# A change to a kernel

A Trainium2 kernel in raw Bass. Each change is traced through the code before it is run; then its result is given, and at the end why.

## The inputs

From the reference program:

~~~python
D_MODEL = 1024
BATCH = 1
SEQ = 256
DEPTH = 2
CHUNK = 64
GDN_HEADS = 8
GDN_DK = 128
GDN_DV = 128
GDN_CONV = 4
GDN_QK = GDN_HEADS * GDN_DK
GDN_V = GDN_HEADS * GDN_DV
GDN_IN = 2 * GDN_QK + 2 * GDN_V + 2 * GDN_HEADS
GDN_DT_MIN = 1e-3
GDN_DT_MAX = 1e-1
S5_GROUP = 16
S5_GROUPS = D_MODEL // S5_GROUP
S5_STATE = 64
S5_DT_MIN = 1e-3
S5_DT_MAX = 1e-1
D_FF = 11 * D_MODEL // 4
N_EXPERTS = 8
TOP_K = 2
D_FF_EXPERT = D_FF // 2
N_EVEN = (DEPTH + 1) // 2
N_ODD = DEPTH // 2
ALPHA = (2 * DEPTH) ** 0.25
BETA_INIT = (8 * DEPTH) ** -0.25
LN_EPS = 1e-5
NORM_EPS = 1e-6
DEPTH_2 = 1
PLE_DIM = 256
CONV_WIDTH = D_MODEL // 2
CONV_HEADS = 8
CONV_K = 3
SGU_WIDTH = D_MODEL // 2
SGU_HEADS = 8
SGU_HEAD_DIM = SGU_WIDTH // SGU_HEADS
CHUNK_2 = 128
MIX_WIDTH = CONV_WIDTH + SGU_WIDTH
IN_PROJ_WIDTH = 3 * CONV_WIDTH + 2 * SGU_WIDTH
N_GROUPS = 4
EXPERTS_PER_GROUP = 8
TOP_K_INNER = 2
D_EXPERT = D_MODEL // 2
EPS = 1e-6
_drawn_inputs = setup_inputs
def setup_inputs(seed=0):
    out = dict(first_inputs(seed))
    for name, value in second_inputs(seed + 1).items():
        if name != "x":
            out[name + "_2"] = value
    return out
def setup_inputs(seed=0):
    import zlib
    import numpy as np
    out = dict(_drawn_inputs(seed))
    spreads = {}
    factors = {'gdn_norm_g': 2.873,
     's5_lam_re': 8.0,
     's5_b_re': 3.083,
     's5_c_re': 3.142,
     'moe_b_router': 8.0,
     'g_sgu_2': 3.185,
     'b_group_2': 6.615,
     'b_router_2': 3.582,
     'g_ple_2': 7.891}
    for name, (base, spread) in spreads.items():
        noise = np.random.default_rng([zlib.crc32(name.encode()), seed]).standard_normal(out[name].shape)
        drawn = base * np.exp(spread * noise) if base else spread * noise
        out[name] = jnp.asarray(drawn.astype(out[name].dtype))
    for name, factor in factors.items():
        out[name] = (out[name] * factor).astype(out[name].dtype)
    return out
~~~

## The kernel

This version passes the check below. Parts that the changes do not touch are left out, as marked.

~~~python
from contextlib import ExitStack
from typing import NamedTuple
import numpy as np
import concourse.bass as bass
from concourse import mybir
F32 = mybir.dt.float32
F32R = mybir.dt.float32r
I32 = mybir.dt.int32
U32 = mybir.dt.uint32
ALU = mybir.AluOpType
ACT = mybir.ActivationFunctionType
AX = mybir.AxisListType
P = 128
SEQ, D = 256, 1024
HALVES, DC = SEQ // P, D // P
HEADS, CHUNK = 8, 64
# ... lines 17 to 34 left out
UNIT = 4096
RING = 3
# ... lines 37 to 45 left out
        self.sem, self.n = sem, 0
# ... lines 47 to 50 left out
def program(nc, I, out, upto="all"):
    ctx = ExitStack()
    with ctx:
# ... lines 54 to 56 left out
        def sem(name):
            if name not in sems:
                sems[name] = ctx.enter_context(nc.semaphore(name))
            return sems[name]
        xres = sb("xres", [P, HALVES, D])
# ... lines 62 to 72 left out
        bank = [psum[:, i, :] for i in range(8)]
# ... lines 74 to 91 left out
        rstd = cs(HALVES, 1)
# ... lines 93 to 122 left out
        ring_r = sb("ring_r", [P, RING, UNIT], F32R)
        xT_r = sb("xT_r", [P, DC, SEQ], F32R)
# ... lines 125 to 143 left out
        ple_low = rounded("ple_low", 0, DC, SEQ)
# ... lines 145 to 169 left out
        x1_high = xT_r.rearrange("p k t -> p (k t)").rearrange("p (h d) -> p h d", h=HALVES)
# ... lines 171 to 182 left out
        def mm(o, lhsT, rhs, start=True, stop=True, **kw):
            return nc.tensor.matmul(o, lhsT, rhs, start=start, stop=stop, **kw)
        TSTAGE = {0: 0, 1: 1, 2: 2, 4: 3, 5: 4, 6: 5}
        D_S5IN, D_GLU, D_WIN2, D_WOUT2, D_PLE, D_END = 0, 8, 24, 44, 52, 60
        WOUT2_ORDER = ((0, 0), (0, 1), (1, 0), (1, 1), (0, 2), (0, 3), (1, 2), (1, 3))
        def dn_place(p):
# ... lines 189 to 194 left out
            if p < D_PLE:
                j, i = WOUT2_ORDER[p - D_WOUT2]
                return U_WOUT2 + j, i
            return U_PLE + 1 + (p - D_PLE) // 4, p % 4
        def dn_columns(p):
            return p < D_GLU or D_WIN2 <= p < D_WIN2 + 12
        def dn_piece(tile, p):
            u, i = dn_place(p)
            if p < D_GLU:
                return tile[:, u % RING, D * i:D * (i + 1)].rearrange("p (k n) -> p k n", k=DC)
            w = tile[:, u % RING, :].rearrange("p (k n) -> p k n", k=DC)
            return w[:, :, i * P:(i + 1) * P] if dn_columns(p) else w[:, 2 * i:2 * i + 2, :]
        def dn_buffer(p):
            t = s5_in_high if p < D_GLU else glu_high if p < D_WIN2 else mix_high if p < D_PLE else ple_high
            return t[:, p % 3, :].rearrange("p (k n) -> p k n", k=DC if dn_columns(p) else 2)
        def dn_high(act, p):
            if p < 3:
                act.wait_ge(sem(f"piece_loaded{p}"), 32)
            else:
                unit_ready(act, dn_place(p)[0])
            if p >= 3:
                act.wait_ge(sem("dense_used"), p - 2)
            act.activation(dn_buffer(p), dn_piece(ring, p), ACT.Copy).then_inc(sem("dense_high"), 1)
        def dn_low(v, p):
            v.wait_ge(sem("dense_high"), p + 1)
            v.tensor_tensor(dn_piece(ring_r, p), dn_piece(ring, p), dn_buffer(p).bitcast(F32), ALU.subtract)\
             .then_inc(sem("dense_low"), 1)
        def dn_columns_tensor(pe, p, o, xh, xlo):
            pe.wait_ge(sem("dense_low"), p + 1)
            wh_, wl_ = dn_buffer(p), dn_piece(ring_r, p)
            for k in range(DC):
                mm(o, wh_[:, k, :], xh[:, k, :], k == 0, False)
                mm(o, wl_[:, k, :], xh[:, k, :], False, False)
                ins = mm(o, wh_[:, k, :], xlo[:, k, :], False, k == DC - 1)
            ins.then_inc(sem("dense_used"), 1)
        def dn_rows_tensor(pe, p, o, xh, xlo):
            pe.wait_ge(sem("dense_low"), p + 1)
            i = dn_place(p)[1]
            wh_, wl_ = dn_buffer(p), dn_piece(ring_r, p)
            for h in range(HALVES):
                t = slice(h * P, (h + 1) * P)
                for k in range(2):
                    kk = 2 * i + k
                    mm(o[h], xh[:, kk, t], wh_[:, k, :], kk == 0, False)
                    mm(o[h], xlo[:, kk, t], wh_[:, k, :], False, False)
                    ins = mm(o[h], xh[:, kk, t], wl_[:, k, :], False, kk == DC - 1)
            ins.then_inc(sem("dense_used"), 1)
# ... lines 242 to 256 left out
            v.reciprocal(rtmp[:, h, :], rtmp[:, h, :]).then_inc(sem("var_inv"), 1)
        def rows_at(n):
            return 4 * ROWS_WRITTEN.index(n)
        def norm_half(v, n, y, xn, h):
            if n < 4:
                quarters = (slice(0, 512), slice(512, 1024))
                if h == 0:
                    v.wait_ge(sem("lnp_loaded"), 32 * (n + 1))
                for f in quarters:
                    ins = v.scalar_tensor_tensor(xn[:, h, f], y[:, h, f], mv[:, h, 0:1], lnp[:, 0, f], ALU.subtract, ALU.mult)
                dve_link(v, ins)
                v.wait_ge(sem("rstd_ready"), 2 * n + h + 1)
                for f in quarters:
                    v.scalar_tensor_tensor(xn[:, h, f], xn[:, h, f], rstd[:, h, :], lnp[:, 1, f], ALU.mult, ALU.add)\
                     .then_inc(sem("rows_normed"), 1)
                return
            v.wait_ge(sem("rstd_ready"), 2 * n + h + 1)
            if n < 7:
                v.tensor_scalar(xn[:, h, :], y[:, h, :], rstd[:, h, :], None, ALU.mult).then_inc(sem("rows_normed"), 2)
            else:
                v.scalar_tensor_tensor(xn[:, h, :], y[:, h, :], rstd[:, h, :], lnp[:, 0, :], ALU.mult, ALU.mult)\
                 .then_inc(sem("rows_normed"), 2)
        def norm_vector(v, n, y, xn):
            for h in range(HALVES):
                norm_half(v, n, y, xn, h)
            v.wait_ge(sem("rows_normed"), rows_at(n) + 4)
        def norm_scalar(act, n):
            for h in range(HALVES):
                norm_root(act, n, h)
        def norm_root(act, n, h):
            act.wait_ge(sem("var_inv"), 2 * n + h + 1)
            act.activation(rstd[:, h, :], rtmp[:, h, :], ACT.Sqrt).then_inc(sem("rstd_ready"), 1)
        def turn_bank(n, h, q):
            return bank[2 * h + q if n < 2 else 4 + 2 * h + q]
        def turn_half(pe, n, xn, h):
            for q in range(2):
                rows = max(m for m in ROWS_WRITTEN if m <= n)
                pe.wait_ge(sem("rows_normed"), rows_at(rows) + 2 * h + (q + 1 if rows < 4 else 2))
                for c in range(4):
                    ins = pe.transpose(turn_bank(n, h, q)[:, c * P:(c + 1) * P],
                                       xn[:, h, (4 * q + c) * P:(4 * q + c + 1) * P], ident)
                ins.then_inc(sem("turned"), 1)
        def turn_tensor(pe, n, xn):
            t = TSTAGE[n]
            for h in range(HALVES):
                if n > 0 or h > 0:
                    turn_half(pe, n, xn, h)
# ... lines 304 to 333 left out
        S = cw(HEADS, P)
# ... lines 335 to 383 left out
        def gd_low(v, s):
            v.wait_ge(sem("gdn_high"), 1 + s + 1)
            v.tensor_tensor(gd_piece(ring_r, s), gd_piece(ring, s), gd_buffer(s).bitcast(F32), ALU.subtract)\
# ... lines 387 to 407 left out
        def gdn_tensor(pe):
            for c in range(QKV):
# ... lines 410 to 412 left out
                wh_, wl_, o = gd_buffer(c), gd_piece(ring_r, c), bank[c % 4][:, 0:SEQ]
                for k in range(DC):
                    mm(o, wh_[:, k, :], gxh[:, k, :], k == 0, False)
                    mm(o, wl_[:, k, :], gxh[:, k, :], False, False)
                    ins = mm(o, wh_[:, k, :], gxl[:, k, :], False, k == DC - 1)
# ... lines 418 to 422 left out
            def z_piece(j, i):
                s = QKV + 4 * j + i
                gd_split(pe, s)
                wh_, wl_ = gd_buffer(s), gd_piece(ring_r, s)
                for h in range(HALVES):
                    o, t = bank[4 + 2 * j + h][:, :], slice(h * P, (h + 1) * P)
                    for k in range(2):
                        kk = 2 * i + k
                        mm(o, gxh[:, kk, t], wh_[:, k, :], kk == 0, False)
                        mm(o, gxl[:, kk, t], wh_[:, k, :], False, False)
                        ins = mm(o, gxh[:, kk, t], wl_[:, k, :], False, kk == DC - 1)
# ... lines 434 to 448 left out
            for G in range(NGRP):
# ... lines 450 to 463 left out
                for i in range(HD):
                    for c, r in enumerate(CH):
                        kk = kT[:, h0 + i, h * P + CHUNK * c:h * P + CHUNK * (c + 1)]
                        mm(bank_own(4 + G % 2)[r, i, :], kk, kk)
# ... lines 468 to 586 left out
            turn_half(pe, 0, xres, 0)
            projected(1, 1)
            awake(10, 4)
        def gdn_scalar(act):
# ... lines 591 to 595 left out
            for c in range(QKV + 3):
                if c < QKV:
                    act.wait_ge(sem("qkv_ps"), c + 1)
                    act.activation(qkvT[:, c, :], bank[c % 4][:, 0:SEQ], ACT.Copy, scale=conv_w[:, c, TAPS - 1:TAPS])\
# ... lines 600 to 609 left out
            act.activation(beta[:, :, :], ba[:, :, 0:HEADS], ACT.Exp, scale=-1.0).then_inc(sem("gates_act"), 1)
            act_link(act, act.activation(sp_a[:, :, :], sp_a[:, :, :], ACT.Exp, scale=-1.0))
# ... lines 612 to 630 left out
            def rows_scaled(G):
                h, h0 = G // 2, HD * (G % 2)
                act.wait_ge(sem("krows_ps"), G + 1)
                for dst, by in ((kd, kd_s), (kbg, kbg_s)):
                    for i in range(HD):
                        act.activation(dst[:, HD * G + i, :], bank[0][:, i * P:(i + 1) * P], ACT.Copy, scale=by[:, h, h0 + i:h0 + i + 1])
                act.wait_ge(sem("vrows_ps"), G + 1)
                for i in range(HD):
                    ins = act.activation(vb[:, HD * G + i, :], bank[1][:, i * P:(i + 1) * P], ACT.Copy, scale=beta[:, h, h0 + i:h0 + i + 1])
# ... lines 640 to 681 left out
            for h in range(HALVES):
                norm_root(act, 0, h)
                turn_half_evacuate(act, 0, None, xT_r, h)
        def gdn_vector(v):
# ... lines 686 to 853 left out
            def x_low(h):
                for q in range(2):
                    o = (slice(None), slice(4 * q, 4 * q + 4), slice(h * P, (h + 1) * P))
                    v.wait_ge(sem("xT_ready"), 2 * h + q + 1)
                    v.tensor_tensor(xl[o], bank3(2 * h + q), xT_r[o].bitcast(F32), ALU.subtract).then_inc(sem("xl_ready"), 1)
            for h in range(HALVES):
                for j in range(2):
# ... lines 861 to 863 left out
                    xs = xres[:, h, 512 * j:512 * j + 512]
                    ins = v.scalar_tensor_tensor(xs, xs, ALPHA, bank[4 + 2 * j + h][:, :], ALU.mult, ALU.add)
                    norm_stats(v, 0, xres, h, j, ins)
                norm_half(v, 0, xres, xres, h)
# ... lines 868 to 874 left out
        def load_norm(eng, n):
            eng.dma_start(lnp[:, 0, :], I["ln_rows"][n, 0]).then_inc(sem("lnp_loaded"), 16)
            eng.dma_start(lnp[:, 1, :], I["ln_rows"][n, 1]).then_inc(sem("lnp_loaded"), 16)
# ... lines 878 to 940 left out
        def ffn_tensor(pe):
            for s, (kind, b, c) in enumerate(FF_ORDER[:FF_LAST]):
                pe.wait_ge(sem("ffn_split"), s + 1)
                wh_, wl_ = ff_buffer(s), ff_piece(ring_r, s)
                f = ff_chunk(b, c)
                if kind == "d":
                    pe.wait_ge(sem("ffn_hid"), f + 1)
                    hh, hl = ff_hh[:, f % 3, :], ff_hl[:, f % 3, :]
                    for h in range(HALVES):
                        t = slice(h * P, (h + 1) * P)
                        for j in range(2):
                            n = slice(512 * j, 512 * j + 512)
                            o = bank[2 * h + j][:, :]
                            mm(o, hh[:, t], wh_[:, n], f == 0, False)
                            mm(o, hl[:, t], wh_[:, n], False, False)
                            ins = mm(o, hh[:, t], wl_[:, n], False, f == NCH - 1)
                else:
# ... lines 958 to 960 left out
                    for k in range(DC):
                        mm(o, wh_[:, k, :], xT_r[:, k, :], k == 0, False)
                        mm(o, wl_[:, k, :], xT_r[:, k, :], False, False)
                        ins = mm(o, wh_[:, k, :], xl[:, k, :], False, k == DC - 1)
                ins.then_inc(sem("ffn_used"), 1)
            for h in range(HALVES):
                t = slice(h * P, (h + 1) * P)
                for s in range(FF_LAST, FF_PIECES):
# ... lines 969 to 972 left out
                    wh_, wl_, hh, hl = ff_buffer(s), ff_piece(ring_r, s), ff_hh[:, f % 3, :], ff_hl[:, f % 3, :]
                    for j in range(2):
                        n = slice(512 * j, 512 * j + 512)
                        o = bank[2 * h + j][:, :]
                        mm(o, hh[:, t], wh_[:, n], False, False)
                        mm(o, hl[:, t], wh_[:, n], False, False)
                        ins = mm(o, hh[:, t], wl_[:, n], False, f == NCH - 1)
                ins.then_inc(sem("ffn_used"), 1)
        def ffn_scalar(act):
            for s in range(FF_PIECES + 5):
# ... lines 983 to 1004 left out
                for i, at_ in enumerate((26, 29, 33, 37)):
                    if at_ <= s < at_ + 2:
# ... lines 1007 to 1009 left out
                        for g2 in range(2):
                            act.activation(bt[:, :, plane, S5_STATE * g2:S5_STATE * (g2 + 1)], t[:, :, :], ACT.Copy,
                                           scale=half_mask[:, g2:g2 + 1]).then_inc(sem("s5_masked"), 1)
# ... lines 1013 to 1015 left out
                if s == 8:
                    act.wait_ge(sem("s5_args"), 2)
                    act.activation(sn, th, ACT.Sin).then_inc(sem("s5_polar"), 1)
                    act.activation(t0, th, ACT.Sin, scale=0.5).then_inc(sem("s5_polar"), 1)
            assert FF_PIECES % 3 == 0
            for p in range(3):
                dn_high(act, D_S5IN + p)
            norm_scalar(act, 1)
            turn_evacuate(act, 1, None, xT_r)
# ... lines 1025 to 1030 left out
        def ffn_vector(v):
            for s in range(FF_PIECES + 5):
# ... lines 1033 to 1037 left out
                if s < FF_PIECES:
                    v.wait_ge(sem("ffn_high"), s + 1)
                    v.tensor_tensor(ff_piece(ring_r, s), ff_piece(ring, s), ff_buffer(s).bitcast(F32), ALU.subtract)\
# ... lines 1041 to 1047 left out
            for p in range(2):
                dn_low(v, D_S5IN + p)
            for h in range(HALVES):
                v.wait_ge(sem("ffn_used"), FF_LAST + h + 1)
                for j in range(2):
                    xs = xres[:, h, 512 * j:512 * j + 512]
                    ins = v.scalar_tensor_tensor(xs, xs, ALPHA, bank[2 * h + j][:, :], ALU.mult, ALU.add)
                    norm_stats(v, 1, xres, h, j, ins)
            norm_vector(v, 1, xres, xres)
            for h in range(HALVES):
                for q in range(2):
                    o = (slice(None), slice(4 * q, 4 * q + 4), slice(h * P, (h + 1) * P))
                    v.wait_ge(sem("xT_ready"), 4 + 2 * h + q + 1)
                    v.tensor_tensor(s5_x_low[o], bank3(2 * h + q), xT_r[o].bitcast(F32), ALU.subtract)\
                     .then_inc(sem("xl_ready"), 1)
            dn_low(v, D_S5IN + 2)
# ... lines 1064 to 1226 left out
        def s5_tensor(pe):
            def projected(c):
                if c >= 2:
                    pe.wait_ge(sem("s5_u_done"), c - 1)
                dn_columns_tensor(pe, D_S5IN + c, bank[c % 2][:, 0:SEQ], xT_r, s5_x_low)
# ... lines 1232 to 1279 left out
            def turned(h, q):
                pe.wait_ge(sem("glu_summed"), 2 * q + h + 1)
                for c in range(4):
                    ins = pe.transpose(bank[2 * q + h][:, c * P:(c + 1) * P],
                                       xres[:, h, 512 * q + c * P:512 * q + (c + 1) * P], ident)
# ... lines 1285 to 1291 left out
            def last_rows(h):
                t = slice(h * P, (h + 1) * P)
                for i in range(1, 4):
                    p = D_GLU + 12 + i
                    if h == 0:
                        pe.wait_ge(sem("dense_low"), p + 1)
                    wh_, wl_ = dn_buffer(p), dn_piece(ring_r, p)
                    for k in range(2):
                        kk = 2 * i + k
                        mm(bank[6 + h][:, :], xT_r[:, kk, t], wh_[:, k, :], False, False)
                        mm(bank[6 + h][:, :], hid_low[:, kk, t], wh_[:, k, :], False, False)
                        ins = mm(bank[6 + h][:, :], xT_r[:, kk, t], wl_[:, k, :], False, kk == DC - 1)
                ins.then_inc(sem("dense_used"), 1 + h)
            pe.wait_ge(sem("s5_gelu"), 2 * DC)
            pe.wait_ge(sem("ln_scaled"), 2)
            for j in range(4):
                for i in range(4 if j < 3 else 1):
                    pe.wait_ge(sem("hid_split"), 2 * i + 2)
                    dn_rows_tensor(pe, D_GLU + 4 * j + i, (bank[2 * j][:, :], bank[2 * j + 1][:, :]), xT_r, hid_low)
# ... lines 1311 to 1321 left out
        def s5_scalar(act):
# ... lines 1323 to 1333 left out
            for c in range(DC):
# ... lines 1335 to 1341 left out
                if c + 3 < DC:
                    dn_high(act, D_S5IN + c + 3)
                act.wait_ge(sem("dense_used"), D_S5IN + c + 1)
                act.activation(uT[:, c, :], bank[c % 2][:, 0:SEQ], ACT.Copy).then_inc(sem("s5_u_done"), 1)
            for q in range(DC):
                if q == DC - 1:
                    act.wait_ge(sem("s5_in_ps"), DC)
                    for i in range(3):
                        dn_high(act, D_GLU + i)
# ... lines 1351 to 1354 left out
                act.activation(xT_r[:, q, :], y, ACT.Gelu).then_inc(sem("s5_gelu"), 1)
                act.activation(s5_hid[:, q, :], y, ACT.Gelu).then_inc(sem("s5_gelu"), 1)
            load_norm(act, 2)
            for p in range(D_GLU + 3, D_GLU + 8):
                dn_high(act, p)
            def gate(j, h):
                act.wait_ge(sem("dense_used"), D_GLU + (8, 14 + 2 * h)[j])
                if j > 0:
                    act.wait_ge(sem("glu_done"), h + 1)
                act.activation(glu_s[:, h, :], bank[4 * j + 2 + h][:, :], ACT.Sigmoid).then_inc(sem("glu_sig"), 1)
# ... lines 1365 to 1367 left out
            for p in range(D_GLU + 8, D_GLU + 11):
                dn_high(act, p)
            gate(0, 0)
            gate(0, 1)
            for p in range(D_GLU + 11, D_WIN2):
                dn_high(act, p)
            split_high(act, 0, 0)
            gate(1, 0)
            evacuated(0, 0)
            evacuated(1, 0)
            gate(1, 1)
            evacuated(0, 1)
            norm_root(act, 2, 0)
            evacuated(1, 1)
            norm_root(act, 2, 1)
# ... lines 1383 to 1395 left out
        def s5_vector(v):
# ... lines 1397 to 1430 left out
            dn_low(v, D_S5IN + 3)
# ... lines 1432 to 1435 left out
            for q in range(DC + 2):
                if q < DC:
                    turned_in(q)
                for c in (2 * q + 4, 2 * q + 5):
                    if c < DC:
                        dn_low(v, D_S5IN + c)
# ... lines 1442 to 1451 left out
            dn_low(v, D_GLU)
            v.tensor_scalar(sums_ln[:, 0, :], bank[0][:, 0:EXPERTS], -1.0, None, ALU.mult)
            v.tensor_tensor(sums_ln[:, 1, :], bank[0][:, EXPERTS:2 * EXPERTS], b_r1, ALU.add).then_inc(sem("ln_scaled"), 1)
            dn_low(v, D_GLU + 1)
            hid_split(v, DC - 1)
            for p in range(D_GLU + 2, D_GLU + 11):
                dn_low(v, p)
            def summed(j, h):
# ... lines 1460 to 1462 left out
                xs = xres[:, h, 512 * j:512 * j + 512]
                v.scalar_tensor_tensor(xs, xs, ALPHA, glu_t, ALU.mult, ALU.add).then_inc(sem("glu_summed"), 1)
            def moments(j, h):
                v.wait_ge(sem("glu_summed"), 2 * j + h + 1)
                ins = v.bn_stats(stats[:, h, j, :], xres[:, h, 512 * j:512 * j + 512])
                if j == 1:
                    row_moments(v, 2, h, ins)
            for h in range(HALVES):
                summed(0, h)
                moments(0, h)
                for p in ((D_GLU + 11, D_GLU + 12), (D_GLU + 13, D_GLU + 14, D_GLU + 15))[h]:
                    dn_low(v, p)
# ... lines 1475 to 1477 left out
            v.wait_ge(sem("lnp_loaded"), 32 * 3)
# ... lines 1479 to 1482 left out
        def centre(v, h, q):
            f = slice(512 * q, 512 * q + 512)
            ins = v.scalar_tensor_tensor(centred[:, h, f], xres[:, h, f], mv[:, h, 0:1], lnp[:, 0, f], ALU.subtract, ALU.mult)
            if q == 1:
                dve_link(v, ins)
        def scale_rows(v, h):
            v.wait_ge(sem("rstd_ready"), 2 * 2 + h + 1)
            for q in range(2):
                f = slice(512 * q, 512 * q + 512)
                v.scalar_tensor_tensor(xres[:, h, f], centred[:, h, f], rstd[:, h, :], lnp[:, 1, f], ALU.mult, ALU.add)\
                 .then_inc(sem("rows_normed"), 1)
        def hid_split(v, z):
            v.wait_ge(sem("s5_gelu"), 2 * z + 2)
            v.tensor_tensor(hid_low[:, z, :], s5_hid[:, z, :], xT_r[:, z, :].bitcast(F32), ALU.subtract)\
# ... lines 1497 to 1510 left out
        xn = ew(HALVES, D)
        emb = ew(HALVES, D)
# ... lines 1513 to 1634 left out
        def moe1_tensor(pe):
# ... lines 1636 to 1660 left out
            def up(e, name, o):
                n = FF_BLOCKS[int(name[1])] * P
                slots = slice(P * (e % 2), P * (e % 2) + P)
                for ab in range(2):
                    i = 2 * M1_STREAM.index(name) + ab
                    pe.wait_ge(sem("m1_split"), NH * e + i + 1)
                    for k in range(DC // 2):
                        kk = DC // 2 * ab + k
                        ins = three(o[:, 0:n], xeh[:, kk, slots], xel[:, kk, slots], half_home(e, i), slice(n * k, n * k + n),
                                    kk == 0, kk == DC - 1)
# ... lines 1671 to 1756 left out
        def moe1_scalar(act):
# ... lines 1758 to 1765 left out
            def outputs(e):
                if e < EXPERTS:
                    act.wait_ge(ped, M1_PE[e - 1, "d2b"])
                for i in range(2):
                    if e == EXPERTS:
                        act.wait_ge(ped, M1_PE[LAST_EXPERT, ("d2a", "d2b")[i]])
                    act.activation(OUT_HIGH[(e - 1) % 2][:, 512 * i:512 * i + 512], bank[4 + i][:, :], ACT.Copy,
                                   scale=gate_slot[:, (e - 1) % 2:(e - 1) % 2 + 1]).then_inc(step, 1)
# ... lines 1774 to 1786 left out
            for h in range(HALVES):
                act.wait_ge(sem("rows_normed"), rows_at(2) + 2 * h + 2)
                act.activation(x1_high[:, h, :], xres[:, h, :], ACT.Copy).then_inc(sem("rows_high"), 1)
# ... lines 1790 to 1836 left out
        def moe1_vector(v):
# ... lines 1838 to 1840 left out
            def low_rows(h):
                v.wait_ge(sem("rows_high"), h + 1)
                v.tensor_tensor(x1_low[:, h, :], xres[:, h, :], x1_high[:, h, :].bitcast(F32), ALU.subtract)\
# ... lines 1844 to 1848 left out
            for h in range(HALVES):
                v.wait_ge(sem("rstd_ready"), 2 * 2 + h + 1)
                ins = v.scalar_tensor_tensor(lgE[:, h, :], lg[:, h, 0:EXPERTS], rstd[:, h, :], sums_ln[:, 1, :], ALU.mult, ALU.add)
# ... lines 1852 to 1879 left out
            def combined(e, *parts):
                for i in parts:
                    v.wait_ge(ped, M1_PE[e, f"c{i}"])
                    xs = xres[:, i // 2, 512 * (i % 2):512 * (i % 2) + 512]
# ... lines 1884 to 1955 left out
        def residual_vector(v, n, alpha):
            for h in range(HALVES):
                for j in range(2):
                    f = slice(512 * j, 512 * j + 512)
                    ins = v.scalar_tensor_tensor(xres[:, h, f], xres[:, h, f], alpha, yacc[:, h, f], ALU.mult, ALU.add)
                    norm_stats(v, n, xres, h, j, ins)
# ... lines 1962 to 2130 left out
        def moe2_scalar(act):
            act.wait_ge(sem("logits_ps"), 2 * HALVES)
            for h in range(HALVES):
                act.wait_ge(sem("rstd_ready"), 2 * 5 + h + 1)
                act.activation(x6_high[:, h, :], xres[:, h, :], ACT.Copy, scale=rstd[:, h, :]).then_inc(sem("rows_high"), 1)
# ... lines 2136 to 2142 left out
            def gathered(g, i):
                act.wait_ge(ped, M2_PE[g, f"x{i}"])
                for c in range(2):
                    q = 2 * i + c
                    ins = act.activation(xe_packs[q // 4][:, q % 4, :], packs_bank(i, g < 0)[:, 2 * P * c:2 * P * (c + 1)], ACT.Copy,
                                         scale=g_cols[:, 1, q:q + 1])
                ins.then_inc(step, 1)
            def outputs(g):
# ... lines 2151 to 2153 left out
                for i in range(2):
                    if g == PACKS:
                        act.wait_ge(ped, M2_PE[LAST_PACK, ("d1", "d3")[i]])
                    act.activation(out_even[:, 0, 512 * i:512 * i + 512], bank[4 + i][:, :], ACT.Copy,
                                   scale=gate_slot[:, (g - 1) % 2:(g - 1) % 2 + 1]).then_inc(step, 1)
# ... lines 2159 to 2180 left out
        def moe2_vector(v):
            for h in range(HALVES):
                logits = bank[2 + h][:, 0:GROUPS2 + EXPERTS2]
                v.wait_ge(sem("logits_ps"), HALVES + h + 1)
                v.wait_ge(sem("rstd_ready"), 2 * 5 + h + 1)
                if h == 0:
                    v.memset(lgE[:, :, GROUPS2:8], -3.0e38)
                v.scalar_tensor_tensor(lgE[:, h, 0:GROUPS2], logits[:, 0:GROUPS2], rstd[:, h, :], b_r2[:, 0:GROUPS2],
                                       ALU.mult, ALU.add)
                ins = v.scalar_tensor_tensor(lg[:, h, 0:GROUPS2 + EXPERTS2], logits, rstd[:, h, :], b_r2, ALU.mult, ALU.add)
# ... lines 2191 to 2205 left out
            for h in range(HALVES):
                v.wait_ge(sem("rows_high"), HALVES + h + 1)
                v.scalar_tensor_tensor(x6_low[:, h, :], xres[:, h, :], rstd[:, h, :], x6_high[:, h, :].bitcast(F32),
# ... lines 2209 to 2227 left out
            def combined(g):
                for i in range(4) if g < PACKS else (0, 2, 1, 3):
                    v.wait_ge(ped, M2_PE[g, f"c{i}"])
                    xs = xres[:, i // 2, 512 * (i % 2):512 * (i % 2) + 512]
# ... lines 2232 to 2266 left out
        OVER_SUM = (xres, xres, xres)
# ... lines 2268 to 2343 left out
        def overflow_scalar(act, n):
            nb = len(OVER_BLOCKS[n])
            step = sem(f"over_step{n}")
            with act.If(over_flag(act, n) == 1):
                with act.Fori(0, OVER_EXPERTS[n]) as it:
                    over_wait(act, n, it, 2)
                    for c in range(DC):
# ... lines 2351 to 2353 left out
                        else:
                            act.activation(xeT[:, c, :], src, ACT.Copy, scale=g_cols[:, 1, c:c + 1])
# ... lines 2356 to 2366 left out
        def overflow_vector(v, n, flag=None):
            nb = len(OVER_BLOCKS[n])
            step = sem(f"over_step{n}")
            rank, gate = ((mask1, comb1), (mask2, comb2), (mask2, comb2))[n]
            with v.If((over_flag(v, n) if flag is None else flag) == 1):
                v.tensor_scalar(iota_over, iota, float(OVER_FIRST[n] + 1), None, ALU.add).then_inc(step, 1)
                with v.Fori(0, OVER_EXPERTS[n]) as it:
                    over_wait(v, n, it, 0)
                    for h in range(HALVES):
                        v.tensor_scalar(sel[:, h, :], iota_over, rank[:, h, it].unsqueeze(1), None, ALU.is_equal)
                    for h in range(HALVES):
                        ins = v.tensor_scalar(selg[:, h, :], iota_over, rank[:, h, it].unsqueeze(1), gate[:, h, it].unsqueeze(1),
                                              ALU.is_equal, ALU.mult)
                    ins.then_inc(step, 1)
                    for b, nch in enumerate(OVER_BLOCKS[n]):
                        over_wait(v, n, it, 5 + 6 * b)
                        v.tensor_tensor(e_hid[:, 0:nch * P], e_silu[0][:, 0:nch * P], bank[1][:, 0:nch * P], ALU.mult)\
                         .then_inc(step, 1)
                        over_wait(v, n, it, 7 + 6 * b)
                        v.tensor_copy(e_hidT[:, 0:nch, :], bank3(2)[:, 0:nch, :]).then_inc(step, 1)
                    over_wait(v, n, it, 5 + 6 * nb)
                    for i in range(4):
                        y = OVER_SUM[n][:, i // 2, 512 * (i % 2):512 * (i % 2) + 512]
                        ins = v.tensor_tensor(y, y, bank[i][:, :], ALU.add)
                    ins.then_inc(step, 1)
                over_wait(v, n, OVER_EXPERTS[n], 0)
                if n == 1:
                    overflow_vector(v, 2)
        mw = Carver(work, moe_end, WORK)
        NC2 = CW // P
        zT = mw(NC2, SEQ + CONV2_TAPS - 1)
        cT = mw(NC2, SEQ)
        ycT = mw(NC2, SEQ)
        ug = mw(HALVES, CW)
        vg = mw(HALVES, CW)
        wsT = mw(SGU_HEADS, P)
        g_sgu = mw(CW)
        r_diag = mw(HALVES, P)
        r_cols, r_cols2 = mw(SEQ), mw(SEQ)
        vst = mw(HALVES, 6)
        vmv = mw(HALVES, 2)
        vrs = mw(HALVES, 1)
        SD = CW // SGU_HEADS
        w_ple = work[:, X2_AT:X2_AT + 2 * D].rearrange("p (k n) -> p k n", k=2)
        pT = front[:, PT_AT:].rearrange("p (k t) -> p k t", k=2)
        ple_whole = work[:, 0:DC * SEQ].rearrange("p (k t) -> p k t", k=DC)
# ... lines 2413 to 2419 stand in the diff
            for h in range(HALVES):
                for q in range(2):
                    o = (slice(None), slice(4 * q, 4 * q + 4), slice(h * P, (h + 1) * P))
                    act.wait_ge(sem("xT_ready"), 4 * t + 2 * h + q + 1)
                    act.activation(xT_r[o], x2_whole[o], ACT.Copy).then_inc(sem("x_rounded"), 1)
        def x2_split(v, n, *halves):
            m = 0 if n == 4 else 1
            for h in halves or range(HALVES):
                for q in range(2):
                    o = (slice(None), slice(4 * q, 4 * q + 4), slice(h * P, (h + 1) * P))
                    v.wait_ge(sem("x_rounded"), 10 * m + 2 * h + q + 1)
                    v.tensor_tensor(x2_low[o], x2_whole[o], xT_r[o].bitcast(F32), ALU.subtract).then_inc(sem("x_split"), 1)
        def mix2_tensor(pe):
            pe.wait_ge(sem("x_split"), 4)
            for j in range(3):
                for c in range(NC2):
                    dn_columns_tensor(pe, D_WIN2 + NC2 * j + c, bank[2 * j + c // 2][:, SEQ * (c % 2):SEQ * (c % 2) + SEQ],
                                      xT_r, x2_low)
                if j == 0:
                    pe.wait_ge(sem("mix2_operand"), HALVES)
                    for h in range(HALVES):
                        ins = mm(bank[6][:, h * P:(h + 1) * P], ones, r_diag[:, h, :])
                    ins.then_inc(sem("side_ps"), 1)
            for j in range(2):
                if j == 1:
                    pe.wait_ge(sem("c_done"), NC2)
                o = tuple(bank[6 + h if j == 0 else h][:, :] for h in range(HALVES))
                if j == 0:
                    pe.wait_ge(sem("side_kept"), 2)
                for i in range(4):
                    dn_rows_tensor(pe, D_WIN2 + 12 + 4 * j + i, o, xT_r, x2_low)
            def mixed():
                pe.wait_ge(sem("z2_done"), NC2)
                pe.wait_ge(sem("mix2_operand"), HALVES + 1)
                for h in range(HALVES):
                    pe.wait_ge(sem("v_normed"), h + 1)
                    for e in range(SGU_HEADS):
                        ins = mm(bank[2 + h][:, SD * e:SD * (e + 1)], wsT[:, e, :], vg[:, h, SD * e:SD * (e + 1)])
                    ins.then_inc(sem("mixed_ps"), 1)
            def gates_turned():
                pe.wait_ge(sem("gelu2_done"), 2 * HALVES)
                for h in range(HALVES):
                    pe.wait_ge(sem("ysgu_done"), h + 1)
                    for c in range(NC2):
# ... lines 2464 to 2466 left out
            for p, (j, i) in enumerate(WOUT2_ORDER):
# ... lines 2468 to 2474 left out
                if p < 6:
                    dn_rows_tensor(pe, D_WOUT2 + p, (bank[4 + 2 * j][:, :], bank[5 + 2 * j][:, :]), y2_high, y2_low)
            def last_rows(h):
                t = slice(h * P, (h + 1) * P)
                for p in (6, 7):
                    if h == 0:
                        pe.wait_ge(sem("dense_low"), D_WOUT2 + p + 1)
                    wh_, wl_, i = dn_buffer(D_WOUT2 + p), dn_piece(ring_r, D_WOUT2 + p), WOUT2_ORDER[p][1]
                    for k in range(2):
                        kk = 2 * i + k
                        mm(bank[6 + h][:, :], y2_high[:, kk, t], wh_[:, k, :], False, False)
                        mm(bank[6 + h][:, :], y2_low[:, kk, t], wh_[:, k, :], False, False)
                        ins = mm(bank[6 + h][:, :], y2_high[:, kk, t], wl_[:, k, :], False, kk == DC - 1)
                ins.then_inc(sem("dense_used"), 1)
            def turned(h, q):
                pe.wait_ge(sem("rows_normed"), rows_at(5) + 2 * q + h + 1)
                for c in range(4):
                    ins = pe.transpose(bank[4 + 2 * q + h][:, c * P:(c + 1) * P],
                                       xres[:, h, 512 * q + c * P:512 * q + (c + 1) * P], ident)
# ... lines 2494 to 2516 left out
        def mix2_scalar(act):
            mix2_loads(act)
            for c in range(NC2):
                dn_high(act, D_WIN2 + 3 + c)
                if c == 0:
                    norm_scalar(act, 4)
                act.wait_ge(sem("dense_used"), D_WIN2 + 2 * (c // 2) + 2)
                act.activation(cT[:, c, :], bank[c // 2][:, SEQ * (c % 2):SEQ * (c % 2) + SEQ], ACT.Copy).then_inc(sem("c_done"), 1)
            for p in range(D_WIN2 + 7, D_WIN2 + 17):
                dn_high(act, p)
# ... lines 2527 to 2529 left out
            dn_high(act, D_WIN2 + 17)
            dn_high(act, D_WIN2 + 18)
            for j in range(2):
                for h in range(HALVES):
                    act.wait_ge(sem("dense_used"), D_WIN2 + 16 + 4 * j)
                    act.activation((ug, vg)[j][:, h, :], bank[6 + h if j == 0 else h][:, :], ACT.Gelu_apprx_tanh,
                                   scale=rstd[:, h, :]).then_inc(sem("gelu2_done"), 1)
                if j == 0:
                    for p in (D_WIN2 + 19, D_WOUT2, D_WOUT2 + 1):
                        dn_high(act, p)
# ... lines 2540 to 2542 left out
            for p in range(D_WOUT2 + 2, D_WOUT2 + 6):
                dn_high(act, p)
# ... lines 2545 to 2547 left out
            for p in range(D_WOUT2 + 6, D_PLE):
                dn_high(act, p)
            norm_scalar(act, 5)
        def mix2_vector(v):
            for h in range(HALVES):
                row_sums(v, 4, xres, h)
            dn_low(v, D_WIN2 + 3)
            for h in range(HALVES):
                v.wait_ge(sem("rstd_ready"), 2 * 4 + h + 1)
                v.tensor_scalar(r_diag[:, h, :], ident, rstd[:, h, :], None, ALU.mult).then_inc(sem("mix2_operand"), 1)
# ... lines 2558 to 2560 left out
            for p in range(D_WIN2 + 4, D_WIN2 + 8):
                dn_low(v, p)
# ... lines 2563 to 2566 left out
            for c in range(NC2):
                dn_low(v, D_WIN2 + 8 + c)
# ... lines 2569 to 2571 left out
                v.wait_ge(sem("dense_used"), D_WIN2 + NC2 + 2 * (c // 2) + 2)
# ... lines 2573 to 2575 left out
            for c in range(NC2):
                dn_low(v, D_WIN2 + 12 + c)
# ... lines 2578 to 2582 left out
                v.wait_ge(sem("dense_used"), D_WIN2 + 2 * NC2 + 2 * (c // 2) + 2)
                v.tensor_tensor(ycT[:, c, :], ycT[:, c, :], bank[4 + c // 2][:, SEQ * (c % 2):SEQ * (c % 2) + SEQ], ALU.mult)\
                 .then_inc(sem("conv2_done"), 1)
            dn_low(v, D_WIN2 + 16)
# ... lines 2587 to 2589 left out
            for p in (D_WIN2 + 17, D_WIN2 + 18, D_WIN2 + 19, D_WOUT2, D_WOUT2 + 1):
                dn_low(v, p)
# ... lines 2592 to 2601 left out
            dn_low(v, D_WOUT2 + 2)
            for h in range(HALVES):
# ... lines 2604 to 2606 left out
                v.tensor_tensor(vg[:, h, :], vg[:, h, :], ug[:, h, :], ALU.mult).then_inc(sem("ysgu_done"), 1)
            for p in range(D_WOUT2 + 3, D_WOUT2 + 6):
                dn_low(v, p)
# ... lines 2610 to 2613 left out
            for p in range(D_WOUT2 + 6, D_PLE):
                dn_low(v, p)
            def summed(h, j):
                v.wait_ge(sem("dense_used"), D_WOUT2 + 6 + (h + 1) * j)
                xs = xres[:, h, 512 * j:512 * j + 512]
                v.tensor_tensor(xs, xs, bank[4 + 2 * j + h][:, :], ALU.add).then_inc(sem("rows_normed"), 1)
            def moments(h, j):
                v.wait_ge(sem("rows_normed"), rows_at(5) + 2 * j + h + 1)
                return v.bn_stats(stats[:, h, j, :], xres[:, h, 512 * j:512 * j + 512])
# ... lines 2623 to 2630 left out
            summed(0, 1)
            row_moments(v, 5, 0, moments(0, 1))
            evacuated(0, 0)
            evacuated(1, 0)
            summed(1, 1)
            evacuated(0, 1)
            ins = moments(1, 1)
            evacuated(1, 1)
            row_moments(v, 5, 1, ins)
        def late_loads(act):
            act.dma_start(lnp[:, 0, :], I["g_final"]).then_inc(sem("lnp_loaded"), 16)
        def emb_tensor(pe, j, h):
            pe.wait_ge(sem("p_loaded"), 32)
            for k in range(2):
                ins = mm(bank[4 + h][:, :], pT[:, k, h * P:(h + 1) * P], w_ple[:, k, 512 * j:512 * j + 512], k == 0, k == 1)
            ins.then_inc(sem("side_ps"), 1)
        def emb_scalar(act, j, h):
            act.wait_ge(sem("side_ps"), 1 + 2 * j + h + 1)
            act.activation(emb[:, h, 512 * j:512 * j + 512], bank[4 + h][:, :], ACT.Copy).then_inc(sem("side_kept"), 1)
        QUARTERS = (0, 2, 1, 3)
        def quarter(t, i):
            return t[:, 4 * (i % 2):4 * (i % 2) + 4, P * (i // 2):P * (i // 2) + P]
        def sums_tensor(pe):
            for i in QUARTERS:
                pe.wait_ge(sem("m2_dve"), M2_DVE[PACKS, f"c{i}"])
                for c in range(4):
                    ins = pe.transpose(combine_bank(i)[:, c * P:(c + 1) * P],
                                       xres[:, i // 2, 512 * (i % 2) + c * P:512 * (i % 2) + (c + 1) * P], ident)
                ins.then_inc(sem("turned"), 1)
            awake(12, 0)
        def sums_evacuate(v):
            for m, i in enumerate(QUARTERS):
                v.wait_ge(sem("turned"), 4 * TSTAGE[6] + m + 1)
                v.tensor_tensor(quarter(ple_whole, i), combine_bank(i).rearrange("p (c t) -> p c t", c=4),
                                bc(g_cols[:, 2, 4 * (i % 2):4 * (i % 2) + 4], 2, P), ALU.mult).then_inc(sem("xT_ready"), 1)
        def sums_round(act):
            for m, i in enumerate(QUARTERS):
                act.wait_ge(sem("xT_ready"), 4 * TSTAGE[6] + m + 1)
                act.activation(quarter(xT_r, i), quarter(ple_whole, i), ACT.Copy).then_inc(sem("x_rounded"), 1)
        def sums_split(v):
            for m, i in enumerate(QUARTERS):
                v.wait_ge(sem("x_rounded"), 10 + m + 1)
                v.tensor_tensor(quarter(ple_low, i), quarter(ple_whole, i), quarter(xT_r, i).bitcast(F32), ALU.subtract)\
# ... lines 2674 to 2712 stand in the diff
        @block.sync
        def _(sp):
            sp.dma_start(xT[:, :, :], I["x_cols"]).then_inc(sem("first_loaded"), 16)
            def load(u, src, n=UNIT):
                sp.dma_start(slot(u)[:, 0:n], src).then_inc(sem(f"unit_loaded{u % RING}"), 16)
            def dense(u, first):
                load(u, I["w_dense"][DENSE_AT[first] + u - first])
            def released(u):
                if u < 0:
                    return
                if u < U_Z:
                    sp.wait_ge(sem("qkv_ps"), 4 * (u + 1))
                elif u < U_WOUT:
                    sp.wait_ge(sem("z_ps"), 2 * (u - U_Z + 1))
                elif u < U_FFN:
                    sp.wait_ge(sem("wout_ps"), 3 + u - U_WOUT)
                elif u < U_S5IN:
                    last = max(s for s in range(FF_PIECES) if ff_unit(s) == u)
                    sp.wait_ge(sem("ffn_used"), last + 1 if last < FF_LAST else FF_PIECES)
                elif u < U_GLU:
                    sp.wait_ge(sem("dense_used"), D_S5IN + 4 * (u - U_S5IN + 1))
                elif u < U_MOE1:
                    sp.wait_ge(sem("dense_used"), D_GLU + 4 * (u - U_GLU + 1))
                elif u < U_WIN2:
                    sp.wait_ge(sem("m1_split"), 2 * (u - U_MOE1 + 1))
                elif u < U_WOUT2:
                    sp.wait_ge(sem("dense_used"), D_WIN2 + 4 * (u - U_WIN2 + 1))
                elif u < U_MOE2:
                    sp.wait_ge(sem("dense_used"), D_WOUT2 + 6 + 2 * (u - U_WOUT2))
            def dense_phase(first, n):
                for u in range(first, first + n):
                    released(u - RING)
                    dense(u, first)
            for i in range(4):
                sp.dma_start(ring[:, 0, i * D:(i + 1) * D], I["w_dense"][DENSE_AT[U_QKV]][:, i * D:(i + 1) * D])\
                  .then_inc(sem(f"piece_loaded{i}" if i < 3 else "unit_loaded0"), 16)
            for u in range(1, RING):
                dense(u, U_QKV)
            for name, dst in (("w_ba", w_ba), ("a_log", a_log), ("dt_bias", dt_bias),
                              ("norm_g", norm_g), ("consts", consts[:, :, :]), ("early", early[:, :, :]), ("x_rows", xres[:, :, :]),
                              ("g_cols", g_cols), ("conv2_w", conv2_w), ("b_sp", b_sp), ("s5_d", s5_d)):
                sp.dma_start(dst, I[name]).then_inc(sem("small_loaded"), 16)
            load_norm(sp, 0)
# ... lines 2756 to 2775 left out
            if LAST >= 3:
# ... lines 2777 to 2783 left out
                for i in (1, 0):
                    sp.wait_ge(sem("ffn_used"), FF_PIECES - 2 - 2 * i)
                    sp.dma_start(lnp[:, i, :], I["ln_rows"][1, i]).then_inc(sem("lnp_loaded"), 16)
# ... lines 2787 to 2814 left out
            if LAST >= 6:
                sp.wait_ge(sem("dense_used"), D_WOUT2)
# ... lines 2817 to 2840 left out
            src = xn if LAST == 7 else xres
# ... lines 2842 to 2846 left out
        def _(pe):
            gdn_tensor(pe)
            turn_tensor(pe, 0, xres)
            phase_end(pe, 1)
            if LAST >= 2:
# ... lines 2852 to 2854 left out
                turn_tensor(pe, 1, xres)
            if LAST >= 3:
                s5_tensor(pe)
            if LAST >= 4:
# ... lines 2859 to 2861 left out
                turn_half(pe, 4, xres, 0)
                turn_half(pe, 4, xres, 1)
# ... lines 2864 to 2874 left out
        def _(act):
# ... lines 2876 to 2881 left out
            if LAST >= 4:
                moe1_scalar(act)
                overflow_scalar(act, 0)
                for p in range(D_WIN2, D_WIN2 + 3):
                    dn_high(act, p)
                norm_scalar(act, 3)
# ... lines 2888 to 2891 left out
            if LAST >= 6:
                moe2_scalar(act)
                overflow_scalar(act, 1)
                for p in range(D_PLE, D_PLE + 2):
                    dn_high(act, p)
                sums_round(act)
                dn_high(act, D_PLE + 2)
# ... lines 2899 to 2901 left out
        def _(v):
# ... lines 2903 to 2908 left out
            if LAST >= 4:
                flag = moe1_vector(v)
                overflow_vector(v, 0, flag)
                for h in range(HALVES):
                    row_sums(v, 3, xres, h)
                for h in range(HALVES):
                    norm_half(v, 3, xres, xres, h)
# ... lines 2916 to 2927 left out
        def _(g):
# ... lines 2929 to 2932 left out
            if LAST >= 4:
                for p in range(D_WIN2, D_WIN2 + 3):
                    dn_low(g, p)
                x2_split(g, 4, 0)
                phase_end(g, 4)
            if LAST >= 6:
                for p in range(D_PLE, D_PLE + 2):
                    dn_low(g, p)
# ... lines 2941 to 2945 left out
    I = {name: nc.dram_tensor(name, a.shape, F32, kind="ExternalInput").ap() for name, a in arrays.items()}
# ... lines 2947 to 3052 left out
~~~

## The check

Each version is built for the chip and then run in the instruction-level simulator with its race detector on. The run must end, and the outputs must be finite and agree with the reference within bounds. A version can fail by a data race, a semaphore race, a deadlock, NaN or inf, wrong values, a read of memory that it has not written, or a refusal by the build. The simulator fills memory that was never written with NaN and refuses most reads of bytes that still belong to an earlier tile.

## Change 1, to the kernel above

~~~diff
--- before.py
+++ after.py
@@ -2413,7 +2413,7 @@
         x2_whole = work[:, X2_AT:X2_AT + DC * SEQ].rearrange("p (k t) -> p k t", k=DC)
         assert X2_AT + 3 * DC * SEQ <= moe_end and s5_tmp_at == S5_TMP, (moe_end, s5_tmp_at)
         assert mw.at <= EXTRA_AT, mw.at
-        ple_g = ug.rearrange("p a b -> p (a b)")[:, 0:512]
+        ple_g = [ug[:, i, :] for i in range(2)]
         ple_t = vg.rearrange("p a b -> p (a b)")[:, 0:512]
         def x2_round(act, n):
             t = TSTAGE[n]
@@ -2674,39 +2674,62 @@
                  .then_inc(sem("x_split"), 1)
         def ple_tensor(pe):
             pe.wait_ge(sem("x_split"), 14)
-            for j in range(2):
-                for i in range(4):
-                    dn_rows_tensor(pe, D_PLE + 4 * j + i, (bank[4 + 2 * j][:, :], bank[5 + 2 * j][:, :]), xT_r, ple_low)
+            for p in range(5):
+                j = p // 4
+                dn_rows_tensor(pe, D_PLE + p, (bank[4 + 2 * j][:, :], bank[5 + 2 * j][:, :]), xT_r, ple_low)
+            for h in range(HALVES):
+                t = slice(h * P, (h + 1) * P)
+                for i in range(1, 4):
+                    p = D_PLE + 4 + i
+                    if h == 0:
+                        pe.wait_ge(sem("dense_low"), p + 1)
+                    wh_, wl_ = dn_buffer(p), dn_piece(ring_r, p)
+                    for k in range(2):
+                        kk = 2 * i + k
+                        mm(bank[6 + h][:, :], xT_r[:, kk, t], wh_[:, k, :], False, False)
+                        mm(bank[6 + h][:, :], ple_low[:, kk, t], wh_[:, k, :], False, False)
+                        ins = mm(bank[6 + h][:, :], xT_r[:, kk, t], wl_[:, k, :], False, kk == DC - 1)
+                ins.then_inc(sem("dense_used"), 1)
         def ple_scalar(act):
             late_loads(act)
             dn_high(act, D_PLE + 3)
             norm_scalar(act, 6)
-            for p in range(D_PLE + 4, D_END):
+            def gate(i):
+                act.wait_ge(sem("dense_used"), D_PLE + (4, 4, 6, 7)[i])
+                if i < 2:
+                    act.wait_ge(sem("rstd_ready"), 2 * 6 + i + 1)
+                if i >= 2:
+                    act.wait_ge(sem("ple_done"), i - 1)
+                act.activation(ple_g[i % 2], bank[4 + i][:, :], ACT.Sigmoid, scale=rstd[:, i % 2, :]).then_inc(sem("ple_sig"), 1)
+            for p in range(D_PLE + 4, D_END - 1):
                 dn_high(act, p)
-            for i in range(4):
-                act.wait_ge(sem("dense_used"), D_PLE + 4 + 4 * (i // 2))
-                if i >= 1:
-                    act.wait_ge(sem("ple_done"), i)
-                act.activation(ple_g, bank[4 + i][:, :], ACT.Sigmoid, scale=rstd[:, i % 2, :]).then_inc(sem("ple_sig"), 1)
-            norm_scalar(act, 7)
+            gate(0)
+            gate(1)
+            dn_high(act, D_END - 1)
+            for h in range(HALVES):
+                gate(2 + h)
+                norm_root(act, 7, h)
         def ple_vector(v):
             v.wait_ge(sem("dense_low"), D_PLE + 2)
             dn_low(v, D_PLE + 2)
             for h in range(HALVES):
                 row_sums(v, 6, xres, h)
-            for p in range(D_PLE + 3, D_END):
+            for p in range(D_PLE + 3, D_END - 1):
                 dn_low(v, p)
             v.wait_ge(sem("side_kept"), 2 + 4)
             for i in range(4):
                 j, h = i // 2, i % 2
+                if i == 1:
+                    dn_low(v, D_END - 1)
                 v.wait_ge(sem("ple_sig"), i + 1)
-                ins = v.tensor_tensor(ple_t, ple_g, emb[:, h, 512 * j:512 * j + 512], ALU.mult)
+                ins = v.tensor_tensor(ple_t, ple_g[h], emb[:, h, 512 * j:512 * j + 512], ALU.mult)
                 ins.then_inc(sem("ple_done"), 1)
                 v.wait_ge(sem("ple_done"), i + 1)
                 xs = xres[:, h, 512 * j:512 * j + 512]
                 norm_stats(v, 7, xres, h, j, v.tensor_tensor(xs, xs, ple_t, ALU.add))
-            v.wait_ge(sem("lnp_loaded"), 32 * 4 + 16)
-            norm_vector(v, 7, xres, xn)
+                if j == 1:
+                    v.wait_ge(sem("lnp_loaded"), 32 * 4 + 16)
+                    norm_half(v, 7, xres, xn, h)
         LAST = {"gdn": 1, "ffn": 2, "s5": 3, "moe1": 4, "mix2": 5, "moe2": 6, "all": 7}[upto]
         STORES = HALVES
         block = ctx.enter_context(nc.Block())
~~~

### Trace

1. The diff by hunk.
 - `ple_g` changes from one 512-wide view of `ug` to a list of two, `ug[:, 0, :]` and `ug[:, 1, :]`. `ug = mw(HALVES, CW)`, and the old flattened 0:512 view with `vg` beside it points to CW = 512, so each entry is [128, 512].
 - `ple_tensor`: five calls of `dn_rows_tensor` (p = 0..4), then for each half h the pieces 5, 6, 7 into `bank[6 + h]`, with one `dense_used` increment per half.
 - `ple_scalar`: `dn_high` of pieces 4..6, then gates 0 and 1, `dn_high` of piece 7, then gate 2, root 0, gate 3, root 1.
 - `ple_vector`: `dn_low` of pieces 3..6, piece 7 moved to i == 1, and `norm_half` per half inside the loop.

2. `dense_used` counts. D_PLE = 52. Before the phase the count must be 52: `dn_buffer` waits use p - 2, and one increment per piece is the convention. The printed mix2 code does this: pieces 44..49 give six, then `last_rows(0)` and, if called, `last_rows(1)` give one each, so 52. In the new phase, pieces 52..56 take it to 57, half 0 to 58, half 1 to 59. The old total was 60. `gate` waits for 52 + (4, 4, 6, 7) = 56, 56, 58, 59. Gates 0 and 1 read banks 4 and 5, complete after piece 55 (count 56). Gate 2 reads bank 6, complete at 58; gate 3 reads bank 7, complete at 59. All match.

3. Does any wait need 60? `dn_high(p)` waits `dense_used >= p - 2`: piece 59 waits 57, reached after piece 56. Piece 58 waits 56, piece 57 waits 55. No printed wait on `dense_used` asks for 60; D_END is the last phase. The printed SP branches of `released` go as far as `U_MOE2`; lines 2817 to 2840 are left out.

4. Buffer slots, `dn_buffer(p)` = slot p % 3 of `ple_high`. Piece 57 uses slot 0, 58 slot 1, 59 slot 2. Piece 57 replaces 54, piece 58 replaces 55, piece 59 replaces 56. The tail loop reads 57, 58, 59 for both halves, and nothing is written after 59. The wait 57 before overwriting slot 2 means piece 56 is done, since the increment is on the last matmul of piece 56 and matmuls complete in program order. No overwrite of a live piece.

5. `dn_piece(ring_r, p)` lies at unit U_PLE + 1 + (p - 52)//4, quarter p % 4. Pieces 56..59 share one unit with distinct quarters, and 52..55 share another unit. `D_PLE + 4 + i` for i in 1..3 gives `dn_place` index p % 4 = 57 % 4 = 1, 2, 3, equal to i, so kk = 2i + k covers rows 2..7. Piece 56 has i = 0: kk 0, 1, `start` true at kk == 0 for both banks 6 and 7. The tail uses start False and stop at kk == 7. Accumulation is complete per half.

6. Is a `first_mm` in the bank lost between? Piece 56 opens bank 6 then bank 7; these are distinct banks, so neither clears the other. Banks 6 and 7 must be free of earlier readers when piece 56 starts. `emb_tensor` uses bank 4 + h only, and its reads by `emb_scalar` precede. The old order wrote piece 56 to the same banks at the same place, with the same waits (`dense_low` 57). The readers of banks 6 and 7 before it are the combine sums evacuated by `sums_evacuate`; `x_split >= 14` follows `xT_ready`, and the split needs rounded quarters that each need the evacuations. All four quarters are therefore read before the first matmul here.

7. Banks 4 and 5: `emb_scalar` reads versus the piece 52 write. The call sites are in lines left out; the diff does not move the first pieces.

8. Does gate 0 read bank 4 while PE writes another bank? PE is in banks 6 and 7 then. Gate 2 reads bank 6 after 58, while PE writes bank 7: different banks. VectorE reads no bank in `ple_vector`, as its operands are `ple_g`, `emb` and `xres`.

9. Deadlock over piece 59. ACT order: high 56, 57, 58, gate 0, gate 1, high 59, gate 2, root 0, gate 3, root 1. VectorE order: low 55..58, wait `side_kept`, i = 0 waits `ple_sig` 1, i = 1 does `dn_low` 59 then waits `ple_sig` 2.
 - High 58 waits `dense_used` 56: pieces 52..55 need low 52..55, which need high 55, earlier on ACT.
 - Gate 0 waits 56 and `rstd_ready` 13, from `norm_scalar(act, 6)`, earlier on ACT and fed by VectorE's `row_sums`, ahead of low 55.
 - High 59 waits 57: piece 56 needs low 56, issued on VectorE before i = 0.
 - `dn_low(59)` waits `dense_high` 60, from ACT after gates 0 and 1, which wait on nothing from i >= 0. No cycle.
 - PE's tail half 0 waits `dense_low` 58, 59, 60: low 60 comes at i = 1, before VectorE waits for `ple_sig` 2.
 - Gate 2 waits `ple_done` 1 (i = 0 multiply), gate 3 `ple_done` 2. VectorE i = 2 waits `ple_sig` 3. No cycle.

10. `dense_low` for 52, 53 comes from the GpSimd engine and `v.wait_ge(sem("dense_low"), D_PLE + 2)` orders it. Unchanged.

11. `ple_g[h]` reuse. Gate 2 overwrites `ple_g[0]` after `ple_done` 1, which the multiply i = 0 increments on completion. Gate 3 overwrites `ple_g[1]` after `ple_done` 2. In `gate`, (i - 1) for i = 2 gives 1, for i = 3 gives 2. Reads by VectorE: multiply i waits `ple_sig` i + 1, an ACT completion count. Correct. `ug[:, 1, :]` bytes: the second half was previously unused in this phase. Do others hold those bytes? `ug` is part of `mw`, carved from `work` at `moe_end` on, below EXTRA_AT by assert. The other half of `vg` and `ug[:, 1]` were free of printed late names: `w_ple` and `x2_whole` sit at X2_AT, with `X2_AT + 3 * DC * SEQ <= moe_end`, below `mw`; `ple_whole` is `work` 0..2048. `xn = ew(HALVES, D)` and `emb` come from another carver whose lines are partly left out. Whether `ew` overlaps `ug[:, 1, :]` is not printed. The printed text shows `emb` being used together with `ug[:, 0, :]` and `vg` already.

12. `ple_t` reuse. The add of iteration i reads `ple_t`; the multiply i + 1 writes it. This was also consecutive before, with `norm_stats` between. At i = 1 `dn_low` lies between; for i = 2 to 3 `norm_half` lies between. `norm_stats`, which is handed the add as `ins`, likely waits for it, so the write after the read is in order.

13. Does gate 2 need `rstd` after root 7 has changed it? `norm_root(act, 7, h)` writes `rstd[:, h, :]`. Gate 2 reads `rstd[:, 0]`, then root 0 writes `rstd[:, 0]`; gate 3 reads `rstd[:, 1]`, then root 1 writes `rstd[:, 1]`. Gates 0 and 1 are earlier on ACT. ACT-to-ACT write after read in a strict FIFO queue; in addition root 0 waits `var_inv` 15, which VectorE reaches only after multiply i = 2, after `ple_sig` 3 from gate 2. Closed by a semaphore.
 The read after write of `rstd` by gates 0 and 1 on ACT is covered by `rstd_ready` 13 and 14.

14. Do the order of `var_inv` and the row moments fit? `norm_stats(v, 7, xres, h, j, ins)` runs for (h, j) = (0,0), (1,0), (0,1), (1,1), as before; the moments at j = 1 are presumably issued there, `rtmp[:, h]` written per half. Its body is left out. In `gdn_vector` the same interleaving occurs: `norm_stats` per j then `norm_half(v, 0, xres, xres, h)`. Now n = 7: after i = 2, `norm_half(7, 0)` waits `rstd_ready` 15, from root 0, which ACT issues right after gate 2 with no dependence on half 1. No deadlock. `rtmp` for half 1 uses another column.

15. `norm_half` for n = 7: `xn[:, h] = y * rstd[h] * lnp[:, 0]`, increments `rows_normed` by 2. `xn` versus `xres` half 1 and `emb`: `xn` and `emb` are separate carves of `ew`. Half 0 of `xn` is written while ACT may run gate 3 and PE the tail of half 1. PE then reads `xT_r`, `ple_low`, `ple_high` and `ring_r`. Does `xn` alias them? Before, `xn` was written after all PE work was done, so this is a new overlap. `ple_low = rounded("ple_low", 0, DC, SEQ)` and `ple_high` are F32R names; `rounded` takes an offset, in lines left out. The tail of half 1 is 18 matmuls after the increment for half 0. If `rounded` places `ple_low` on bytes of `work` the order of `xn` would matter; the `ew` base is not printed. `emb` must not hit live data, and `xn` sits immediately before it, but that alone does not say where `xn` starts. `ple_whole` occupies `work` 0..2048, alive until the split; `xn` starting there would not be harmless if `ple_low`, given offset 0, shares those bytes, since PE still reads it after the split.

16. The omitted `norm_vector` wait: `v.wait_ge(sem("rows_normed"), rows_at(n) + 4)` is gone for n = 7. It ordered VectorE after itself; the next readers are the output stores by SP. `src = xn if LAST == 7`; the SP wait is in lines 2842 or so, left out. STORES = HALVES shows stores per half. They need `rows_normed`, since a wait on VectorE's own queue could not order SP. What follows on VectorE after `ple_vector` is only the block end. `rows_normed` increments come in order, 2 for half 0 and then 2 for half 1, as before.

17. `lnp_loaded` 32 * 4 + 16 = 144 is waited at i = 2 and again at i = 3, before each `norm_half`. `norm_half` n = 7 has no other wait on it. Legal.

18. Operand legality: `ACT.Sigmoid` from a PSUM bank to SBUF [128, 512], scale a [P, 1] column; unchanged forms. On PE the tail matmuls are fp32r of the same shapes as `last_rows` of the passing s5 phase. In the tail, half 1 has no `dense_low` wait but follows half 0 on PE, whose waits already reached 60.

19. Does the semaphore `dense_used` have increments by one engine only? PE alone. `ple_sig` ACT alone, `ple_done` VectorE alone. No ambiguity of who meets a wait.

20. Weighing. Every printed count, slot and bank closes. The riskiest accesses are `ug[:, 1, :]` as the second gate buffer, closed for reuse by `act.wait_ge(sem("ple_done"), i - 1)`, and the early `xn` half 0 write, whose placement against live PE operands is not printed. No printed line shows a fault, so the forecast is a pass.

Verdict before the run: it passes the check (chance of passing: 84 in 100).

### Result

The version passed the check.

## Why change 1 passed

A near version failed with a data race:

~~~text
RaceCondition: Single-core race (core 0)
READ(sb_small) without proper synchronization with prior op WRITE(sb_small) which is Activation instruction #872, but this READ is only synchronized with Activation instructions through #871.
Prior Instruction I-12527 : ACT Activation wait:S[var_inv]>=13 out=[dt.float32@sb_small_set+28:[[56, 128], [1, 1]]] in=[dt.float32@sb_small_set+30:[[56, 128], [1, 1]], 0, 1, 0] func=ActivationFunctionType.Sqrt  update:S[rstd_ready]++1
[cut]
~~~

From that version to this one:

~~~diff
--- before.py
+++ after.py
@@ -2697,4 +2697,6 @@
             def gate(i):
                 act.wait_ge(sem("dense_used"), D_PLE + (4, 4, 6, 7)[i])
+                if i < 2:
+                    act.wait_ge(sem("rstd_ready"), 2 * 6 + i + 1)
                 if i >= 2:
                     act.wait_ge(sem("ple_done"), i - 1)
~~~

The riskiest place is `scale=rstd[:, i % 2, :]` in `gate(0)` and `gate(1)`. `norm_scalar(act, 6)` writes `rstd` on the same ScalarE queue, and the checker does not take queue order as ordering that write before the read. The line that keeps it right is `act.wait_ge(sem("rstd_ready"), 2 * 6 + i + 1)`, values 13 and 14.

The near version lacks exactly those two lines. Its message names a Sqrt waiting `var_inv` 13, which is `norm_root(act, 6, 0)`, #872. The message names no reader; it is likely `gate(0)`. There the latest `dense_used` value waited for is 56, pieces 52 to 55. The last of their `dn_high` copies, piece 55, is issued just before `norm_scalar(act, 6)`, which fits "only through #871".

The original loop was protected indirectly. It ran `dn_high` of piece 59 before any gate, waiting 57. That needs piece 56, its `dense_low` and its `dense_high`, a copy issued after both roots. Moving piece 59 behind the gates removed this chain.

The rule comes from the message. The Trainium skill reports stale same-engine reads, a ScalarE accumulator output used as the next `scale` among them; with three copies between, as here, chip harm is not shown (not run).

The trace in hindsight. The forecast was right. Step 13 decides it: gates 0 and 1 are "covered by `rstd_ready` 13 and 14", and 2 * 6 + i + 1 gives those values. It does not say why the wait is now needed: the old order got it through piece 59's wait for 57.

Steps 6, 7, 11, 14, 15 and 16 rest partly on left-out lines: combine banks, `emb` call sites, `ew` and `rounded` placement, `norm_stats`, the stores. The pass settles in the simulator the open doubts about `ug[:, 1, :]` and about writing `xn` half 0 beside the last 18 matmuls. Step 20 ranks those two as riskiest and omits `rstd`.

To carry over. When a reorder moves an instruction past a read on the same engine, list what its wait ordered indirectly: here the wait for 57 on piece 59 was what covered the `rstd` write, so the earlier gates needed their own `rstd_ready` wait.
